# A change to a kernel

A Trainium2 kernel in Tile. Each change is traced through the code before it is run; then its result is given, and at the end why.

## The inputs

From the reference program:

~~~python
D_MODEL = 1024
BATCH = 1
SEQ = 1024
DEPTH = 2
DEC_BATCH = 8
DEC_SEQ = 8
PAST_LEN = 8192
PAGE_SIZE = 128
N_MIXERS = 2
N_CONV_LAYERS = (DEPTH + 1) // 2
N_SSM_LAYERS = DEPTH // 2
CONV_WIDTH = 31
GROUP_SIZE = 16
N_GROUPS = D_MODEL // GROUP_SIZE
STATE_DIM = 64
D_FF = int(math.ceil(8 * D_MODEL / 3 / 256)) * 256
EPS = 1e-6
DT_MIN = 1e-3
DT_MAX = 1e-1
kernel_name = "hybrid_conformer_conv_s5_decoder_step"
~~~

The reference program's inputs, by name, type and shape:

~~~text
x_prompt: float32 [1, 1024, 1024]
x_sample: float32 [8, 8, 1024]
cache_conv: float32 [1, 8, 30, 1024]
state_ssm_re: float32 [1, 8, 64, 64]
state_ssm_im: float32 [1, 8, 64, 64]
norm_mix: float32 [2, 1024]
norm_ffn: float32 [2, 1024]
norm_final: float32 [1024]
conv_w_pw1: float32 [1, 1024, 2048]
conv_b_pw1: float32 [1, 2048]
conv_w_dw: float32 [1, 31, 1024]
conv_b_dw: float32 [1, 1024]
conv_ln_g: float32 [1, 1024]
conv_ln_b: float32 [1, 1024]
conv_w_pw2: float32 [1, 1024, 1024]
ssm_lam_re: float32 [1, 64, 64]
ssm_lam_im: float32 [1, 64, 64]
ssm_log_dt: float32 [1, 64]
ssm_b_re: float32 [1, 64, 64, 16]
ssm_b_im: float32 [1, 64, 64, 16]
ssm_c_re: float32 [1, 64, 16, 64]
ssm_c_im: float32 [1, 64, 16, 64]
ssm_d: float32 [1, 1024]
ssm_w_glu: float32 [1, 1024, 2048]
ssm_b_glu: float32 [1, 2048]
ffn_w_gate: float32 [2, 1024, 2816]
ffn_w_up: float32 [2, 1024, 2816]
ffn_w_down: float32 [2, 2816, 1024]
~~~

## The kernel

This version passes the check below. Parts that the changes do not touch are left out, as marked.

~~~python
import math
from contextlib import ExitStack, contextmanager, nullcontext
import concourse.bass as bass
import concourse.tile as tile
from concourse import mybir
from concourse._compat import with_exitstack
F32 = mybir.dt.float32
F32R = mybir.dt.float32r
I32 = mybir.dt.int32
AF = mybir.ActivationFunctionType
ALU = mybir.AluOpType
P = 128
D = 1024
NFB = D // P
SEQ = 1024
NB, NS = 8, 8
L = 8
NCK = SEQ // L
NCOL = NB + NCK
NT = L * NCOL
# ... lines 21 to 27 left out
YLAG = 2
LAG = 2
LATE = 4
G, C, PS = 64, 16, 64
GF = P // C
GU = GF // 2
# ... lines 34 to 37 left out
TB = 68
CH = ((0, 408), (408, 408), (816, 272))
HT, QT = NT // 2, NT // 4
NPR, NKP = NFF // 2, NFB // 2
K_GM0, K_GF0, K_GM1, K_GF1, K_GFIN = 0, 8, 16, 24, 32
# ... lines 43 to 45 left out
K_GREP = K_DREP + G
K_BREP = K_GREP + G
# ... lines 48 to 53 left out
NK = K_RJ + P + L
@with_exitstack
def decoder_kernel(ctx: ExitStack, tc: tile.TileContext, A):
    nc = tc.nc
    V, S, PE, GP, SP = nc.vector, nc.scalar, nc.tensor, nc.gpsimd, nc.sync
    cpool = ctx.enter_context(tc.tile_pool(name="cpool", bufs=1))
# ... lines 60 to 64 left out
    dram = ctx.enter_context(tc.tile_pool(name="dram", bufs=1, space=bass.MemoryType.DRAM))
    cst = cpool.tile([P, NK], F32, name="cst")
    ident = cst[:, K_ID : K_ID + P]
    ones = cpool.tile([P, P], F32, name="ones")
    GP.memset(ones, 1.0)
    def big(name, dt=F32):
        return bpool.tile([P, NT], dt, tag="big", name=name)
    def claim(t):
        GP.memset(t[:, :1], 0.0)
    @contextmanager
    def later(n):
        at = tc.cur_priority
        tc.cur_priority = at + n
        yield
        tc.cur_priority = at
    def col(k, i=0):
        return cst[:, k + i : k + i + 1]
    def mm_bank(name):
        return psum.tile([P, 512], F32, tag="mm", name=name)
    def aux_bank(name):
        return paux.tile([P, 512], F32, tag="aux", name=name)
    def banks(name):
        return [mm_bank(f"{name}_{i}") for i in range(3)]
    def fetch_weight(src, name):
        w = wpool.tile([P, D], F32, tag="w", name=name, bufs=3)
        SP.dma_start(w, src)
        return w, name
    def split_weight(w, name, behind=None, ordered=False):
        wh = wpool.tile([P, D], F32R, tag="wg", name=f"{name}h", bufs=6)
# ... lines 94 to 96 left out
        wl = wpool.tile([P, D], F32R, tag="wg", name=f"{name}l", bufs=6)
        with tc.issue_after(behind.ins) if behind else nullcontext():
            V.tensor_sub(wl, w, wh.bitcast(F32))
        return wh, wl
    def load_weight(src, name, behind=None):
        return split_weight(*fetch_weight(src, name), behind)
    def product(ps, w, wcols, x, first, last, chunks=range(len(CH))):
        wh, wl = w[0][:, wcols], w[1][:, wcols]
        for i, (a, b) in enumerate(((wh, x[0]), (wh, x[1]), (wl, x[0]))):
            for c in chunks:
                o, n = CH[c]
                PE.matmul(ps[c][:, :n], a, b[:, o : o + n], start=first and i == 0, stop=last and i == 2)
    def kcols(k):
        return slice(k * P, (k + 1) * P)
    def split_scaled(x, gain, name):
        h = big(f"{name}h", F32R)
        tc.keep_in_program_order(S.activation(h, x, AF.Copy, scale=gain))
        lo = big(f"{name}l", F32R)
        V.scalar_tensor_tensor(lo, x, gain, h.bitcast(F32), op0=ALU.mult, op1=ALU.subtract)
        return h, lo
    def split(x, name):
        h = big(f"{name}h", F32R)
        S.activation(h, x, AF.Copy)
        lo = big(f"{name}l", F32R)
        V.tensor_sub(lo, x, h.bitcast(F32))
        return h, lo
    class sums:
        mm = out = root = dg = None
    def feature_sum(accs, o, n, scale, add, name):
        nb = n // TB
        ps = aux_bank(f"{name}ps")
        for c in range(nb):
            b = o + c * TB
            for i, acc in enumerate(accs):
                sums.mm = PE.matmul(
                    ps[:TB, c : c + 1], acc[:, b : b + TB], ones[:, 0:1], start=i == 0, stop=i == len(accs) - 1
                )
# ... lines 134 to 150 stand in the diff
                E.tensor_mul(q, q, t)
        return q
    def diagonal(q, o, n, name, place=big, E=V):
        dg = place(f"{name}dg")
        nb = n // TB
        sums.dg = E.tensor_mul(
            dg[:TB, :n].rearrange("p (c t) -> p c t", t=TB),
            ident[:TB, :TB].unsqueeze(1).to_broadcast([TB, nb, TB]),
            q[:, :nb].unsqueeze(2).to_broadcast([TB, nb, TB]),
        )
        return dg
    def spread(q, out, o, n, name, place=big, at=0, E=V):
        dg = diagonal(q, o, n, name, place, E)
        for i, (co, cn) in enumerate(CH):
            if o <= co < o + n:
                ps = aux_bank(f"{name}p{i}")
                PE.matmul(ps[:, :cn], ones[:TB], dg[:TB, co - o : co - o + cn], start=True, stop=True)
                S.activation(out[:, co - at : co - at + cn], ps[:, :cn], AF.Copy)
    def spread_steps(q, ps, o, n, name, E):
        dg = diagonal(q, o, n, name, E=E)
        for j in range(o // NCOL, (o + n) // NCOL):
            PE.matmul(
                ps[:, :NCOL],
                cst[:TB, K_RJ + L - j : K_RJ + L - j + P],
                dg[:TB, j * NCOL - o : (j + 1) * NCOL - o],
                start=o == HT and j == o // NCOL,
                stop=o == QT and j == (o + n) // NCOL - 1,
            )
    class SquareSum:
# ... lines 180 to 182 left out
        def add(self, x, fb, o=0, n=NT):
            c = slice(o, o + n)
            E = GP if self.pool(fb, o) else V
            if self.acc is None:
# ... lines 187 to 191 left out
            else:
                self.k += 1
                t = self.piece(f"{self.name}sq{self.k}")
                S.activation(t[:, :n], x[:, c], AF.Square)
                self.last = E.tensor_add(acc, acc, t[:, :n])
        def inv(self, o, n, E=V):
            nm = f"{self.name}_{o}"
            return inv_sqrt(feature_sum([self.acc], o, n, 1.0 / D, EPS, nm), nm, E)
    xt = []
    SP.dma_start(cst[:, :K_GFIN], A["cst"][:, :K_GFIN])
    first_w = []
    for fb in range(NFB):
        t = big(f"x{fb}")
        SP.dma_start(t, A["xT"][fb * P : (fb + 1) * P])
        xt.append(t)
        if fb < 2:
            first_w.append(fetch_weight(A["pw1"][fb * NFB], f"p{'vg'[fb]}0"))
    SP.dma_start(cst[:, K_GFIN:], A["cst"][:, K_GFIN:])
    silu = spool.tile([P, 1], F32, tag="silu", name="silu", bufs=1)
    GP.memset(silu, 0.0)
    S.activation(silu, silu, AF.Copy)
    xn = []
    for fb in range(NFB):
        xn.append(split_scaled(xt[fb], col(K_GM0, fb), f"c{fb}"))
# ... lines 216 to 218 left out
    for fb in (0, 1, 3, 5, 2, 4, 6, 7):
        t = accs[0] if fb == 2 else accs[1] if fb == 0 else big(f"r0sq{fb}")
        if fb in (0, 1, 3):
# ... lines 222 to 224 left out
        if fb in (1, 3, 5):
# ... lines 226 to 232 left out
    dg = big("rsdg")
# ... lines 234 to 236 left out
    prev = cpool.tile([TB, NT // TB], F32, name="prev")
    V.tensor_copy(prev, q)
    ssm = {}
    def ssm_parameters():
# ... lines 241 to 281 left out
        V.tensor_scalar(q, q, magic, None, op0=ALU.subtract)
# ... lines 283 to 296 left out
        V.tensor_scalar(fh, fh, 768.0, None, op0=ALU.subtract)
# ... lines 298 to 304 left out
        for lv in range(NLV):
            V.tensor_scalar(tr[:, lv * G : (lv + 1) * G], fh, float(L << lv), None, op0=ALU.mult)
        V.tensor_scalar(tq, tr, magic, None, op0=ALU.add)
        V.tensor_scalar(tq, tq, magic, None, op0=ALU.subtract)
        V.tensor_sub(tr, tr, tq)
        for lv in range(NLV):
            t = tr[:, lv * G : (lv + 1) * G]
            V.scalar_tensor_tensor(t, fl, float(L << lv), t, op0=ALU.mult, op1=ALU.add)
        V.tensor_scalar(tq, tr, magic, None, op0=ALU.add)
        V.tensor_scalar(tq, tq, magic, None, op0=ALU.subtract)
# ... lines 315 to 331 left out
        V.tensor_scalar(zsf, zsf, col(K_SIG), None, op0=ALU.mult)
# ... lines 333 to 336 left out
        V.tensor_scalar(nr, ar, 1.0, None, op0=ALU.subtract)
# ... lines 338 to 349 left out
        V.tensor_scalar(t1, cfi, col(K_KI), None, op0=ALU.mult)
        V.scalar_tensor_tensor(kcr, cfr, col(K_KR), t1, op0=ALU.mult, op1=ALU.add)
        V.tensor_scalar(t1, cfr, col(K_KI), None, op0=ALU.mult)
        V.scalar_tensor_tensor(kci, cfi, col(K_KR), t1, op0=ALU.mult, op1=ALU.subtract)
# ... lines 354 to 378 left out
        for nm in ("v1", "w1", "tt", "tc", "ts"):
            ssm[nm] = [dram.tile([P, D], F32, name=f"st_{nm}{fb}") for fb in range(NFB)]
# ... lines 381 to 396 left out
    def ssm_tables(pool, u):
        fb, half = u // 2, u % 2
        g0 = u * GU
        gs = slice(g0, g0 + GU)
# ... lines 401 to 434 left out
        shape = [P, GU, C, L + 1]
# ... lines 436 to 453 left out
        ps = aux_bank(f"kr{u}")
# ... lines 455 to 465 left out
        tv = tt[:, :512].rearrange("p (gc i) -> p gc i", i=L)
        V.tensor_scalar(tv, kv, col(K_MJ, 0), None, op0=ALU.mult)
# ... lines 468 to 472 left out
    def rotations(fb):
        gs = slice(fb * GF, (fb + 1) * GF)
        tcos, tsin, t1 = [big(f"rot{fb}_{i}") for i in range(3)]
        cv, sv, tmp = [t[:, :D].rearrange("p (g n) -> p g n", n=NCK) for t in (tcos, tsin, t1)]
        GP.tensor_copy(cv[:, :, 0], ssm["zc"][:, 0, gs])
        GP.tensor_copy(sv[:, :, 0], ssm["zs"][:, 0, gs])
        for lv in range(NLV):
            k = 1 << lv
            shp = [P, GF, k]
            ck = ssm["zc"][:, lv, gs].unsqueeze(2).to_broadcast(shp)
            sk = ssm["zs"][:, lv, gs].unsqueeze(2).to_broadcast(shp)
            c0, s0 = cv[:, :, :k], sv[:, :, :k]
            c1, s1 = cv[:, :, k : 2 * k], sv[:, :, k : 2 * k]
            ta = tmp[:, :, :k]
            GP.tensor_mul(c1, c0, ck)
            GP.tensor_mul(ta, s0, sk)
            GP.tensor_sub(c1, c1, ta)
            GP.tensor_mul(s1, s0, ck)
            GP.tensor_mul(ta, c0, sk)
            GP.tensor_add(s1, s1, ta)
        SP.dma_start(ssm["tc"][fb], tcos[:, :D])
        SP.dma_start(ssm["ts"][fb], tsin[:, :D])
# ... lines 495 to 512 left out
    def operand(out, n, spec, get, E, temp, EL=V):
# ... lines 514 to 520 left out
    def halfprod(ps, a, ac, an, b, first, last, subs=(0, 1), at=0):
        for i, (ah, bh) in enumerate(((0, 0), (0, 1), (1, 0))):
            for s in subs:
                bo = bh * HT + s * QT
                mm = PE.matmul(
# ... lines 526 to 534 left out
    class Mixed:
# ... lines 536 to 539 left out
        def temp(self, nm=""):
# ... lines 541 to 559 left out
        def combine(self, i, p):
# ... lines 561 to 564 left out
            E = V if p == NKP - 1 or p % 2 and i != 4 else GP
# ... lines 566 to 574 left out
        def after(self, i, last):
# ... lines 576 to 592 left out
    def ffn_up(layer, name, mixed, tp, temp, extra=None):
# ... lines 594 to 603 left out
        def seven(q, *works, first=False):
# ... lines 605 to 619 left out
            for i, share in shares.items():
                if first:
                    mixed.before(i)
                for (kind, c, done), raw in zip(works, raws):
                    nm = f"{name}{kind}{q}"
                    g = wpool.tile([P, D], F32R, tag="wg", name=f"{nm}a{i}", bufs=6)
                    operand(
                        g, 512, ASUM[i], raw.get, GP,
                        lambda: tp.tile([P, 512], F32, tag="ws", name=f"{nm}s{i}", bufs=2),
# ... lines 629 to 631 left out
                    for p in range(NKP):
                        mm = halfprod(ps, g, p * P, 512, comb[i, p], p == 0, p == NKP - 1)
                    for w, sign, begin, last in share:
                        for s in range(2):
# ... lines 636 to 638 left out
                            else:
                                evac = (V.tensor_add if sign > 0 else V.tensor_sub)(t, t, m)
# ... lines 641 to 649 left out
        for q in range(NPR):
            t0, t1 = big(f"{name}t{q}_0"), big(f"{name}t{q}_1")
            c = {"11": t0[:, :HT], "12": t0[:, HT:], "21": t1[:, :HT], "22": t1[:, HT:]}
            def gated(w):
                o = (int(w[1]) - 1) * HT
                r = mixed.ratio[:, o : o + HT]
                E = V if q == 0 and w == "21" else GP
# ... lines 657 to 662 left out
            if q > 0:
                evac = seven(q, gate)
# ... lines 665 to 673 left out
            else:
                evac = seven(q, up)
# ... lines 676 to 681 left out
    def ffn_down(layer, name, on_chunk, on_block, before_last, ws, bg, bs):
# ... lines 683 to 712 left out
        def operands(i, p):
            last = i == order[-1]
# ... lines 715 to 717 left out
                ga = wpool.tile([P, D], F32R, tag="wg", name=f"{name}da{i}_{p}", bufs=6)
# ... lines 719 to 722 left out
            nm = f"{name}d{i}_{p}"
            operand(
                ga, 512, ASUM[i], lambda w: raw("a", w, p, i), GP,
                lambda: ws.tile([P, 512], F32, tag="ws", name=f"{nm}s", bufs=2),
# ... lines 727 to 742 left out
        def done(j, w, o=None, n=HT):
# ... lines 744 to 801 left out
        for p in range(NPR):
            if p >= len(ops):
                ops.append(operands(i, p))
            for j in range(NJ):
                mm = halfprod([bank[j]], ops[p][0], j * P, 512, ops[p][1], p == 0, p == NPR - 1, (0,))
# ... lines 807 to 811 left out
        def end(j, s):
# ... lines 813 to 820 left out
        for j in range(NJ):
            with tc.issue_after(sums.mm.ins) if j == NJ - 1 else nullcontext():
                for p in range(NPR):
                    mm = halfprod([bank[j]], ops[p][0], j * P, 512, ops[p][1], p == 0, p == NPR - 1, (1,), 1)
# ... lines 825 to 842 left out
    yt, ln = [], {}
    with tc.tile_pool(name="conv", bufs=2) as cv:
        def pointwise(fb):
            if fb == 0:
                wv, wg = first_w
            else:
                wv = load_weight(A["pw1"][fb], f"pv{fb}", added if fb == 1 else ln["first"])
                wg = load_weight(A["pw1"][NFB + fb], f"pg{fb}", ln["first"])
            pv, pg = banks(f"pv{fb}"), banks(f"pg{fb}")
            if fb == 0:
                for k in range(NFB):
                    product(pv, wv, kcols(k), xn[k], k == 0, k == NFB - 1)
                    with tc.issue_after(summed.ins) if k == NFB - 2 else nullcontext():
                        product(pg, wg, kcols(k), xn[k], k == 0, k == NFB - 1)
            else:
                for p, w in ((pv, wv), (pg, wg)):
# ... lines 859 to 861 left out
            for p, (o, n) in zip(pv, CH):
                V.tensor_mul(v[:, o : o + n], p[:, :n], rs[:, o : o + n])
            for p, (o, n) in zip(pg, CH):
                m = V.tensor_mul(sg[:, o : o + n], p[:, :n], rs[:, o : o + n])
            ln.setdefault("first", m)
            S.activation(sg, sg, AF.Sigmoid, bias=col(K_B1G, fb))
            V.scalar_tensor_tensor(v, v, col(K_B1V, fb), sg, op0=ALU.add, op1=ALU.mult)
            return v
        def toeplitz(wr, fb, q):
            shp = [P, 2 * NM, C, L]
            t = cv.tile(shp, F32, tag="tz", name=f"tz{fb}_{q}", bufs=3)
            with tc.issue_after(squared.ins) if fb == 0 else nullcontext():
                ln["toeplitz", q] = (V if fb >= NFB - 2 and q % 2 else GP).tensor_mul(
                    t,
                    wr[:, q * 2 * NM : (q + 1) * 2 * NM].unsqueeze(2).to_broadcast(shp),
                    cst[:, K_MC : K_MC + C].unsqueeze(1).unsqueeze(3).to_broadcast(shp),
                )
            return t
        def relayout(fb, v):
            f0 = slice(fb * P, (fb + 1) * P)
            vj = v.rearrange("p (j n) -> p j n", n=NCOL)
            vs = dram.tile([P, L, NCK], F32, name=f"vs{fb}")
            SP.dma_start(vs, vj[:, :, NB:])
            u = big(f"u{fb}")
            uv = u[:, : GF * (PADC + NCK)].rearrange("p (g n) -> p g n", g=GF)
            GP.memset(uv[:, :, :PADC], 0.0)
            SP.dma_start(uv[:, :, PADC:], vs.rearrange("(g c) j n -> (c j) g n", g=GF))
            tail = cv.tile([P, L, 4], F32, tag="tail", name=f"tail{fb}")
            V.tensor_copy(tail, vj[:, :, NCOL - 4 :])
            SP.dma_start(A["vtail"][f0], tail)
            win = cv.tile([P, NB, WIN], F32, tag="win", name=f"win{fb}")
            SP.dma_start(win, A["cache"][f0])
            V.tensor_copy(win[:, :, HIST:].rearrange("p b j -> p j b"), vj[:, :, :NB])
            SP.dma_start(A["vwin"][f0], win)
            y = big(f"y{fb}")
            ysm = y.rearrange("p (j n) -> p j n", n=NCOL)[:, :, :NB].rearrange("p j b -> p b j")
            part = cv.tile([P, 2, NB, NS], F32, tag="part", name=f"part{fb}")
            for k in range(W):
                acc, x, tap = part[:, k % 2], win[:, :, k : k + NS], col(K_TAP, fb * W + k)
                if k < 2:
                    with tc.issue_after(ln["first"].ins) if fb < 2 else nullcontext():
                        V.tensor_scalar(acc, x, tap, None, op0=ALU.mult)
                else:
                    V.scalar_tensor_tensor(acc, x, tap, acc, op0=ALU.mult, op1=ALU.add)
            V.tensor_add(ysm, part[:, 0], part[:, 1])
            wr = cv.tile([P, GF * NM, L], F32, tag="wr", name=f"wr{fb}")
            SP.dma_start(wr, A["wrep"][fb])
            return uv, wr, y
        def depthwise(fb, uv, wr, y):
            yu = big(f"yu{fb}")
            yuv = yu[:, : GF * NCK].rearrange("p (g n) -> p g n", g=GF)
            ys = dram.tile([P, L, NCK], F32, name=f"ys{fb}")
            for h in range(2):
                ps = aux_bank(f"dw{fb}_{h}")
                for g in range(GU):
# ... lines 917 to 923 stand in the diff
                            start=m == 0,
                            stop=m == NM - 1,
                        )
# ... lines 927 to 939 stand in the diff
                )
                SP.dma_start(y.rearrange("p (j n) -> p j n", n=NCOL)[hp, :, NB:], ys[hp])
            return evac
        def prepare_late():
            dg = diagonal(ln["m"], 0, NT, "ls", E=GP)
            ps = aux_bank("ls")
            for j in range(L):
                PE.matmul(
                    ps[:, :NCOL],
                    cst[:TB, K_RJ + L - j : K_RJ + L - j + P],
                    dg[:TB, j * NCOL : (j + 1) * NCOL],
                    start=j == 0,
                    stop=j == L - 1,
                )
            ln["steps"] = big("cs")[:, :NCOL]
            S.activation(ln["steps"], ps[:, :NCOL], AF.Copy)
        def late_samples(fb):
            def sample(t):
                return t.rearrange("p (j n) -> p j n", n=NCOL)[:, :, :NB]
            y = sample(staged[fb][2])
            V.scalar_tensor_tensor(y, y, col(K_BDW, fb), sample(ln["c"]), op0=ALU.add, op1=ALU.subtract)
            sq = cv.tile([P, L, NB], F32, tag="lsq", name=f"lsq{fb}", bufs=1)
# ... lines 962 to 979 stand in the diff
                nb = NT // TB
                ln["whole"] = mm_bank("ln")
                for i, x in enumerate((ln["s"], ln["q"])):
                    for k in range(nb):
                        at = i * nb + k
                        PE.matmul(
                            ln["whole"][:TB, at : at + 1],
                            x[:, k * TB : (k + 1) * TB],
                            ones[:, 0:1],
# ... lines 989 to 1006 stand in the diff
            if fb < NFB - LATE:
                if fb == 0:
                    ln["s"] = big("lnsum")
                    V.tensor_scalar(ln["s"], yt[0], bias, None, op0=ALU.add)
                else:
                    V.scalar_tensor_tensor(ln["s"], yt[fb], bias, ln["s"], op0=ALU.add, op1=ALU.add)
                if fb < NFB - LATE - 1:
                    return
                ln["c"], ln["q"] = big("lnc"), big("lnsq")
                ln["m"] = feature_sum([ln["s"]], 0, NT, 2.0 / D, 0.0, "lc")
                spread(ln["m"], ln["c"], 0, NT, "lc")
                prepare_late()
                V.scalar_tensor_tensor(ln["s"], ln["c"], -float(NFB - LATE), ln["s"], op0=ALU.mult, op1=ALU.add)
                for k in range(fb + 1):
                    deviations(k)
            elif fb < NFB - 2:
                late_deviations(fb)
        def late_deviations(fb, o=0, n=NT):
            y, c = [t[:, o : o + n].rearrange("p (j n) -> p j n", n=NCOL)[:, :, NB:] for t in (yt[fb], ln["c"])]
            V.tensor_sub(y, y, c)
        def deviations(fb):
            V.scalar_tensor_tensor(yt[fb], yt[fb], col(K_BDW, fb), ln["c"], op0=ALU.add, op1=ALU.subtract)
            if fb == 0:
                S.activation(ln["q"], yt[fb], AF.Square)
            else:
                t = big(f"lnd{fb}")
                S.activation(t, yt[fb], AF.Square)
                V.tensor_add(ln["q"], ln["q"], t)
        staged = []
        for fb in range(NFB + LAG):
            if fb == 1:
                with later(400):
                    ssm_parameters()
            if 4 <= fb < 6:
                if fb == 4:
                    transpose_powers()
                replicate_powers((fb - 4) * C // 2, C // 2)
            if fb < NFB:
                staged.append(relayout(fb, pointwise(fb)))
            if 2 <= fb < NFB:
                rotations(fb - 2)
            if fb >= LAG:
                k = fb - LAG
                if k == NFB - LATE:
                    moments(k - 1)
                    for i in range(k, fb):
                        late_samples(i)
                if NFB - LATE <= k and fb < NFB:
                    late_samples(fb)
                evac = depthwise(k, *staged[k])
                yt.append(staged[k][2])
                if k > 0 and k != NFB - LATE:
                    with tc.issue_after(evac.ins):
                        moments(k - 1)
    with tc.tile_pool(name="lnp", bufs=2) as lp:
        def chunk_tile(tag, name, bufs=2):
            return lp.tile([P, CH[0][1]], F32, tag=tag, name=name, bufs=bufs)
        nb = NT // TB
        ps = ln["whole"]
        sm, var = [lp.tile([TB, nb], F32, tag="ls", name=f"ls{i}", bufs=2) for i in range(2)]
        V.tensor_scalar(sm, ps[:TB, :nb], 1.0 / D, None, op0=ALU.mult)
        V.tensor_scalar(var, ps[:TB, nb : 2 * nb], 1.0 / D, EPS, op0=ALU.mult, op1=ALU.add)
        tc.keep_in_program_order(S.activation(silu, silu, AF.Silu))
        for t, late in zip((sm, var), ln["sums"]):
# ... lines 1071 to 1097 stand in the diff
                if fb > 1:
                    with tc.issue_after(last[fb % 2].ins):
                        if fb >= NFB - 2:
                            late_deviations(fb, o, n)
                        V.tensor_mul(y, y, lr[:, :n])
                else:
                    V.tensor_mul(y, y, lr[:, :n])
                last[fb % 2] = V.tensor_sub(y, y, lm[:, :n])
                S.activation(y, y, AF.Silu, bias=col(K_LNB, fb), scale=col(K_LNG, fb))
# ... lines 1107 to 1123 stand in the diff
    with ExitStack() as st:
        tab, mix = [st.enter_context(tc.tile_pool(name=nm, bufs=2)) for nm in ("tab", "mix0")]
        ahead = 3
        p2w = [load_weight(A["pw2"][fb], f"pw2_{fb}") for fb in range(ahead)]
        p2p = [[None] * len(CH) for _ in range(ahead)]
        for ci in range(len(CH)):
            for fb in range(ahead):
                p2p[fb][ci] = mm_bank(f"p2_{fb}_{ci}")
            for k in range(NFB):
                for fb in range(ahead):
                    product(p2p[fb], p2w[fb], kcols(k), yn[k], k == 0, k == NFB - 1, (ci,))
# ... lines 1135 to 1147 stand in the diff
            t = xt[fb]
            w = load_weight(A["pw2"][fb], f"pw2_{fb}")
            ps = banks(f"p2_{fb}")
            for k in range(NFB):
                product(ps, w, kcols(k), yn[k], k == 0, k == NFB - 1)
            for p, (o, n) in zip(ps, CH):
                V.tensor_add(t[:, o : o + n], t[:, o : o + n], p[:, :n])
# ... lines 1155 to 1164 stand in the diff
        fb = turn[at]
        stash[fb] = {}
        for nm in ("v1", "w1", "tt", "tc", "ts"):
            if at >= 3 and nm in ("tc", "ts") or at == 1 and nm in ("tt", "tc", "ts"):
                t = wpool.tile([P, D], F32, tag="wg", name=f"ld_{nm}{fb}", bufs=6)
            elif at == 1:
                t = wpool.tile([P, D], F32, tag="w", name=f"ld_{nm}{fb}", bufs=3)
            else:
                t = big(f"ld_{nm}{fb}")
            SP.dma_start(t[:, :D], ssm[nm][fb])
            stash[fb][nm] = t
    hs = [dram.tile([P, L, NCOL], F32, name=f"hs{fb}") for fb in range(NFB)]
    rsu = cpool.tile([P, NCOL], F32, name="rsu")
    step_ps = []
    def store_x(fb, o, n):
        js = slice(o // NCOL, (o + n) // NCOL)
        SP.dma_start(hs[fb][:, js], xt[fb][:, o : o + n].rearrange("p (j n) -> p j n", n=NCOL))
    def step_scales(ss, o, n):
        E = V if o < HT else GP
        q = ss.inv(o, n, E)
        yield
        if not step_ps:
            step_ps.append(aux_bank("steps"))
        spread_steps(q, step_ps[0], o, n, f"steps{o}", E)
        V.tensor_copy(prev[:, o // TB : (o + n) // TB], q)
    with layer0:
        bg, bs = [layer0.enter_context(tc.tile_pool(name=nm, bufs=2)) for nm in ("bg0", "bs0")]
        ffn_down(0, "f0", step_scales, store_x, lambda: [load_stash(fb) for fb in range(2)], ws, bg, bs)
    su = {}
    def load_u(at):
        fb = turn[at]
        su[fb] = big(f"su{fb}").rearrange("p (g n) -> p g n", g=GF)
        return SP.dma_start(su[fb], hs[fb].rearrange("(g c) j n -> (c j) g n", g=GF))
    with tc.tile_pool(name="ssm", bufs=6) as sm:
        s0 = sm.tile([P, G, NB], F32, tag="s0", name="s0", bufs=1)
        pend = sm.tile([P, G, NB], F32, tag="pend", name="pend", bufs=1)
        fc = sm.tile([P, G], F32, tag="fc", name="fc", bufs=1)
        fs = sm.tile([P, G], F32, tag="fs", name="fs", bufs=1)
        def swapped(at):
            fb = turn[at]
            if at == 0:
                for h in range(2):
                    x = su[fb][:, h * GU : (h + 1) * GU]
                    V.tensor_mul(x, x, step_ps[0][:, :NCOL].unsqueeze(1).to_broadcast([P, GU, NCOL]))
                V.tensor_copy(rsu, step_ps[0][:, :NCOL])
            else:
                GP.tensor_mul(su[fb], su[fb], rsu.unsqueeze(1).to_broadcast([P, GF, NCOL]))
# ... lines 1212 to 1222 left out
        def state_inputs(fb, hf):
            st, uv = stash[fb], su[fb]
            pst = aux_bank(f"pq{fb}_{hf}")
            p1 = [mm_bank(f"p1_{fb}_{hf}_{pr}") for pr in range(2)]
            halves[fb, hf] = p1, pst
            for k in range(GU):
# ... lines 1229 to 1233 left out
                PE.matmul(
                    pst[:, k * NCK : (k + 1) * NCK],
                    st["v1x"][:, gl].rearrange("p h q -> p (h q)"),
                    uv[:, gl, NB:],
# ... lines 1238 to 1240 left out
        def states(fb, hf):
            st = stash[fb]
            p1, pst = halves[fb, hf]
            g0 = fb * GF + hf * GU
            gs = slice(g0, g0 + GU)
# ... lines 1246 to 1248 left out
            rot, rt, cw = [sm.tile([P, 576], F32, tag="r", name=f"r{fb}_{hf}_{i}") for i in range(3)]
# ... lines 1250 to 1252 left out
            cwv = cw[:, : GU * (NCOL + 1)].rearrange("p (g n) -> p g n", g=GU)
            swv = sw[:, : GU * (NCOL + 1)].rearrange("p (g n) -> p g n", g=GU)
            for pr in range(2):
                p1v = p1[pr][:, : 2 * NCOL].rearrange("p (g n) -> p g n", g=2)
                q = slice(pr * 2, pr * 2 + 2)
                V.tensor_mul(rotv[:, q], p1v[:, :, NB:], cosv[:, q])
                S.activation(pend[:, g0 + pr * 2 : g0 + pr * 2 + 2], p1v[:, :, :NB], AF.Copy)
            V.tensor_mul(rt[:, :512], pst, st["ts"][:, o : o + 512])
            V.tensor_add(rot[:, :512], rot[:, :512], rt[:, :512])
            for k in range(GU):
                V.tensor_tensor_scan(
                    rtv[:, k],
                    ssm["m8"][:, g0 + k : g0 + k + 1].to_broadcast([P, NCK]),
# ... lines 1266 to 1270 left out
            S.activation(cwv[:, :, :NB], s0[:, gs], AF.Copy)
            V.memset(cwv[:, :, NB : NB + 1], 0.0)
            V.memset(swv[:, :, : NB + 1], 0.0)
            V.tensor_mul(cwv[:, :, NB + 1 :], rtv, cosv)
            turned = V.tensor_mul(swv[:, :, NB + 1 :], rtv, sinv)
            S.activation(fc[:, gs], cwv[:, :, NCOL], AF.Copy)
            S.activation(fs[:, gs], swv[:, :, NCOL], AF.Copy)
            halves[fb, hf] = cwv, swv
            return turned
        def outputs(fb, hf, yu):
            st, uv = stash[fb], su[fb]
            cwv, swv = halves.pop((fb, hf))
            for pr in range(2):
                py = (mm_bank if pr == 0 else aux_bank)(f"py{fb}_{hf}_{pr}")
                pyv = py[:, : 2 * NCOL].rearrange("p (g n) -> p g n", g=2)
                for i in range(2):
                    k = pr * 2 + i
                    gl = hf * GU + k
                    gc = slice(gl * P, (gl + 1) * P)
                    PE.matmul(pyv[:, i], st["tt"][:, gc], uv[:, gl], start=True, stop=False)
                    PE.matmul(pyv[:, i], st["w1"][:, gc], cwv[:, k, :NCOL], start=False, stop=False)
                    PE.matmul(pyv[:, i], st["w1s"][:, gc], swv[:, k, :NCOL], start=False, stop=True)
                gl = hf * GU + pr * 2
                S.activation(yu[:, gl * NCOL : (gl + 2) * NCOL], py[:, : 2 * NCOL], AF.Gelu_apprx_tanh)
        gs = [dram.tile([P, L, NCOL], F32, name=f"gs{fb}") for fb in range(NFB)]
        def store_y(fb, yu):
# ... lines 1297 to 1304 stand in the diff
            GP.tensor_sub(lo, y, h.bitcast(F32))
            return h, lo
        first = load_u(0)
        swapped(0)
        with tc.issue_after(first.ins):
            load_u(1)
            SP.dma_start(s0, A["s0"])
            wg0 = fetch_weight(A["glu"][NFB], "gg0")
        swapped(1)
        wg0 = split_weight(*wg0)
        pg0 = banks("gg0")
        state_inputs(turn[0], 0)
        yn = {}
        for at, fb in enumerate(turn):
            if at + 2 < NFB:
# ... lines 1320 to 1326 stand in the diff
                if hf == 0:
                    state_inputs(fb, 1)
                elif at + 1 < NFB:
                    state_inputs(turn[at + 1], 0)
                outputs(fb, hf, yu)
            store_y(fb, yu)
            if at + 2 < NFB:
                swapped(at + 2)
            if at > 0:
                yn[turn[at - 1]] = halved(turn[at - 1], y)
# ... lines 1337 to 1343 stand in the diff
        V.tensor_add(fx, fx, fc)
        SP.dma_start(A["stp"], fx)
        s0x = sm.tile([P, G, NB], F32, tag="s0x", name="s0x", bufs=1)
        SP.dma_start(s0x, A["s0x"])
        shp = [P, G, NB]
        with tc.issue_after(turned.ins):
            V.tensor_mul(s0, s0, ssm["p8"].unsqueeze(2).to_broadcast(shp))
            V.tensor_mul(s0x, s0x, ssm["q8"].unsqueeze(2).to_broadcast(shp))
        V.tensor_add(s0, s0, s0x)
        V.tensor_add(s0, s0, pend)
        SP.dma_start(A["sts"], s0)
    layer1 = ExitStack()
    ws = layer1.enter_context(tc.tile_pool(name="ws1", bufs=2))
    with ExitStack() as st:
        up, mix = [st.enter_context(tc.tile_pool(name=nm, bufs=2)) for nm in ("up1", "mix1")]
        xt = []
        for fb in range(NFB):
# ... lines 1361 to 1371 stand in the diff
                    product(p, w, kcols(k), yn[k], k == turn[0], k == turn[-1])
            part(pv, wv, turn[:done])
            part(pg, wg, turn[done:])
            part(pv, wv, turn[done:])
            sg = big(f"gs_{fb}")
            for p, (o, n) in zip(pg, CH):
                S.activation(sg[:, o : o + n], p[:, :n], AF.Sigmoid, bias=col(K_BGG, fb))
            for p, (o, n) in zip(pv, CH):
                V.scalar_tensor_tensor(
                    sg[:, o : o + n], p[:, :n], col(K_BGV, fb), sg[:, o : o + n], op0=ALU.add, op1=ALU.mult
                )
            V.tensor_add(xt[fb], xt[fb], sg)
            if fb == 0:
                scale1 = big("scale1")
                spread(prev, scale1, 0, NT, "scale1")
                mixed = Mixed(1, K_GF1, "f1", scale1, mix, (0, 1, 2, 3))
            mixed.feed(fb)
        ffn_up(1, "f1", mixed, ws, lambda: up.tile([P, HT], F32, tag="u0", name="u0", bufs=6))
    def finish(ss, o, n):
        rs = big(f"fin{o}r")
        claim(rs)
        q = ss.inv(o, n)
        yield
        def place(nm):
            return fin.tile([P, HT], F32, tag="bs", name=nm, bufs=2)
        dg = diagonal(q, o, n, f"fin{o}", place)
        ps = aux_bank(f"fin{o}")
        PE.matmul(ps[:, :n], ones[:TB], dg[:TB, :n], start=True, stop=True)
        S.activation(rs[:, :n], ps[:, :n], AF.Copy)
        share = {HT: 4, HT + QT: NFB, 0: 5}.get(o, 1)
        w = 4 if o >= HT else 2
        yield
        for fb0 in range(0, NFB, w):
            y = big(f"o{fb0}_{o}")[:, : w * n].rearrange("p (f n) -> p f n", f=w)
            for k in range(w):
                fb = fb0 + k
                if fb < share:
                    S.activation(y[:, k], xt[fb][:, o : o + n], AF.Copy, scale=col(K_GFIN, fb))
                    GP.tensor_mul(y[:, k], y[:, k], rs[:, :n])
                else:
                    V.scalar_tensor_tensor(
                        y[:, k], xt[fb][:, o : o + n], col(K_GFIN, fb), rs[:, :n], op0=ALU.mult, op1=ALU.mult
                    )
            out = A["yT"][fb0 * P : (fb0 + w) * P, o : o + n].rearrange("(f p) n -> p f n", p=P)
            SP.dma_start(out, y)
            yield
    with layer1:
        bg, fin = [layer1.enter_context(tc.tile_pool(name=nm, bufs=2)) for nm in ("bg1", "bs1")]
        ffn_down(1, "f1", finish, None, None, ws, bg, fin)
_OUT = {
    "yT": (D, NT),
    "vtail": (D, L, 4),
    "vwin": (D, NB, WIN),
    "stp": (P, G),
    "sts": (P, G, NB),
}
def _layout(i):
# ... lines 1429 to 1431 left out
    xp = i["x_prompt"][0].reshape(NCK, L, D).transpose(2, 1, 0)
    xs = i["x_sample"].transpose(2, 1, 0)
    a["xT"] = np.concatenate([xs, xp], axis=2).reshape(D, NT)
    def blocks(w):
        k, n = w.shape
# ... lines 1437 to 1452 left out
    cst = np.zeros((P, NK), f32)
# ... lines 1454 to 1469 left out
        return np.repeat(v.reshape(G, C).T, L, axis=0)
# ... lines 1471 to 1526 left out
    for k, shape in _OUT.items():
# ... lines 1528 to 1533 left out
~~~

## The check

Each version is built for the chip and then run in the instruction-level simulator with its race detector on. The run must end, and the outputs must be finite and agree with the reference within bounds. A version can fail by a data race, a semaphore race, a deadlock, NaN or inf, wrong values, a read of memory that it has not written, or a refusal by the build. The simulator fills memory that was never written with NaN and refuses most reads of bytes that still belong to an earlier tile. Tile gives a tile its slot at its first write; tiles of one tag take their slots in the order in which the code first writes them, while other ready work may be reordered; a deadlock over slots is found when the kernel is built.

## Change 1, to the kernel above

~~~diff
--- before.py
+++ after.py
@@ -134,17 +134,15 @@
         s = spool.tile([TB, nb], F32, tag="st", name=f"{name}s", bufs=8)
         sums.out = V.tensor_scalar(s, ps[:TB, :nb], scale, add, op0=ALU.mult, op1=ALU.add)
         return s
-    def inv_sqrt(s, name, E=V, between=lambda: None):
+    def inv_sqrt(s, name, E=V):
         sh = list(s.shape)
         q, t = [spool.tile(sh, F32, tag="st", name=f"{name}{i}", bufs=8) for i in "qt"]
         V.tensor_scalar(q.bitcast(I32), s.bitcast(I32), -0.5, float(0x5F3759DF), op0=ALU.mult, op1=ALU.add)
         for _ in range(3):
             E.tensor_mul(t, q, s)
-            between()
             if E is V:
                 V.scalar_tensor_tensor(t, t, -0.5, q, op0=ALU.mult, op1=ALU.mult)
                 sums.root = V.scalar_tensor_tensor(q, t, 1.5, q, op0=ALU.add, op1=ALU.mult)
-                between()
             else:
                 E.tensor_mul(t, t, q)
                 E.tensor_scalar(t, t, -0.5, 1.5, op0=ALU.mult, op1=ALU.add)
@@ -917,7 +915,7 @@
                     if g % 2 == 0:
                         tz = toeplitz(wr, fb, h * 2 + g // 2)
                     for m in range(NM):
-                        PE.matmul(
+                        ln["dw"] = PE.matmul(
                             ps[:, g * P : (g + 1) * P],
                             tz[:, (g % 2) * NM + m].rearrange("p c i -> p (c i)"),
                             uv[:, h * GU + g, PADC - m : PADC - m + NCK],
@@ -927,13 +925,17 @@
                 if fb < NFB - LATE:
                     evac = S.activation(yu[:, h * 512 : (h + 1) * 512], ps, AF.Copy)
                 else:
+                    b = K_BREP + (fb - (NFB - LATE)) * GF + h * GU
+                    bias = [cst[:, b + g : b + g + 1] for g in range(GU)]
+                    pg = ps.rearrange("p (g n) -> p g n", g=GU)
+                    yg = yuv[:, h * GU : (h + 1) * GU]
+                    end = fb == NFB - 1 and h == 1
+                    if end:
+                        late_moments(fb, h, pg, bias)
                     for g in range(GU):
-                        b = K_BREP + (fb - (NFB - LATE)) * GF + h * GU + g
-                        gc = slice(g * NCK, (g + 1) * NCK)
-                        evac = S.activation(
-                            yuv[:, h * GU + g], ps[:, gc], AF.Identity, bias=cst[:, b : b + 1]
-                        )
-                    late_moments(fb, h, yuv[:, h * GU : (h + 1) * GU])
+                        evac = S.activation(yg[:, g], pg[:, g], AF.Identity, bias=bias[g])
+                    if not end:
+                        late_moments(fb, h, yg)
                 hp = slice(h * PS, (h + 1) * PS)
                 SP.dma_start(
                     ys[hp].rearrange("(g c) i n -> (c i) g n", g=GU), yuv[:, h * GU : (h + 1) * GU]
@@ -962,18 +964,26 @@
             S.activation(sq, y, AF.Square)
             for acc, x in (("s", y), ("q", sq)):
                 V.tensor_add(sample(ln[acc]), sample(ln[acc]), x)
-        def late_moments(fb, h, y):
+        def late_moments(fb, h, y, bias=None):
             first, last = fb == NFB - LATE and h == 0, fb == NFB - 1 and h == 1
             both = big(f"late{fb}_{h}")
             t, sq = both[:, : GU * NCOL], both[:, GU * NCOL :]
             tv = t.rearrange("p (g n) -> p g n", g=GU)
             GP.memset(tv[:, :, :NB], 0.0)
-            V.tensor_sub(tv[:, :, NB:], y, ln["steps"][:, NB:].unsqueeze(1).to_broadcast([P, GU, NCK]))
+            if bias is not None:
+                for g in range(GU):
+                    V.scalar_tensor_tensor(
+                        tv[:, g, NB:], y[:, g], bias[g], ln["steps"][:, NB:], op0=ALU.add, op1=ALU.subtract
+                    )
+            else:
+                V.tensor_sub(tv[:, :, NB:], y, ln["steps"][:, NB:].unsqueeze(1).to_broadcast([P, GU, NCK]))
             S.activation(sq, t, AF.Square)
             if first:
                 ln["late"] = both
-            elif not last:
-                V.tensor_add(ln["late"], ln["late"], both)
+            else:
+                for o in (0, GU * NCOL):
+                    c = slice(o, o + GU * NCOL)
+                    V.tensor_add(ln["late"][:, c], ln["late"][:, c], both[:, c])
             if fb < NFB - 1:
                 return
             if not last:
@@ -989,18 +999,21 @@
                             start=True,
                             stop=True,
                         )
-                ln["sums"] = [[mm_bank(f"late{s}_{i}") for i in range(2)] for s in range(2)]
-                both = ln["late"]
+                return
+            ln["scale"] = big("scale0")
+            with tc.issue_after(ln["toeplitz", 2].ins), tc.issue_after(ln["dw"].ins):
+                spread(prev, ln["scale"], 0, NT, "scale0", E=GP)
+            ln["sums"] = [[mm_bank(f"late{s}_{i}") for i in range(2)] for s in range(2)]
             for s, banks in enumerate(ln["sums"]):
                 for i in range(2):
                     for g in range(GU):
                         o = (s * GU + g) * NCOL + i * TB
                         PE.matmul(
                             banks[i][:TB, :L],
-                            both[:, o : o + TB],
+                            ln["late"][:, o : o + TB],
                             cst[:, K_MJ : K_MJ + L],
-                            start=not last and g == 0,
-                            stop=last and g == GU - 1,
+                            start=g == 0,
+                            stop=g == GU - 1,
                         )
         def moments(fb):
             bias = col(K_BDW, fb)
@@ -1071,27 +1084,25 @@
             tv = t.rearrange("p (j i) -> p i j", i=2)
             for i in range(2):
                 V.scalar_tensor_tensor(tv[:, i], late[i][:TB, :L], 1.0 / D, tv[:, i], op0=ALU.mult, op1=ALU.add)
-        def scales(o, n, var, sm, between):
-            sq = lp.tile(list(sm.shape), F32, tag="lm", name=f"lm{o}", bufs=2)
-            V.tensor_mul(sq, sm, sm)
-            V.tensor_sub(var, var, sq)
-            between()
-            q = inv_sqrt(var, f"lv{o}", between=between)
-            V.tensor_mul(sm, sm, q)
+        sq = lp.tile([TB, nb], F32, tag="lm", name="lm", bufs=1)
+        V.tensor_mul(sq, sm, sm)
+        V.tensor_sub(var, var, sq)
+        root = inv_sqrt(var, "lv")
+        V.tensor_mul(sm, sm, root)
+        def scales(o, n):
             out = []
-            for nm, t in (("r", q), ("m", sm)):
+            for nm, t in (("r", root), ("m", sm)):
                 out.append(chunk_tile(f"ln{nm}", f"ln{nm}{o}", 2))
-                spread(t, out[-1], o, n, f"l{nm}{o}", lambda x: chunk_tile("dg", x), o)
+                b = t[:, o // TB : (o + n) // TB]
+                spread(b, out[-1], o, n, f"l{nm}{o}", lambda x: chunk_tile("dg", x), o)
             return out
-        with tc.issue_after(ln["toeplitz", 2].ins):
-            for fb in range(NFB - 2, NFB):
-                rotations(fb)
         yn = [(big(f"n{fb}h", F32R), big(f"n{fb}l", F32R)) for fb in range(NFB)]
         def apply(o, n, lr, lm):
             c = slice(o, o + n)
             def low(fb):
                 h, lo = yn[fb]
-                V.tensor_sub(lo[:, c], yt[fb][:, c], h[:, c].bitcast(F32))
+                E = GP if fb % 2 else V
+                lows[E] = E.tensor_sub(lo[:, c], yt[fb][:, c], h[:, c].bitcast(F32))
             last = [None, None]
             for fb in range(NFB):
                 y = yt[fb][:, c]
@@ -1107,17 +1118,16 @@
                 S.activation(yn[fb][0][:, c], y, AF.Copy)
                 if fb > 0:
                     low(fb - 1)
-                yield
             low(NFB - 1)
-        work = iter(())
-        for o, n in CH:
-            b = slice(o // TB, (o + n) // TB)
-            pair = scales(o, n, var[:, b], sm[:, b], lambda: next(work, None))
-            for _ in work:
-                pass
-            work = apply(o, n, *pair)
-        for _ in work:
-            pass
+        lows = {}
+        pairs = [scales(*CH[0])]
+        for i, (o, n) in enumerate(CH):
+            if i + 1 < len(CH):
+                pairs.append(scales(*CH[i + 1]))
+            apply(o, n, *pairs[i])
+        with tc.issue_after(lows[GP].ins):
+            for fb in range(NFB - 2, NFB):
+                rotations(fb)
     xt = []
     layer0 = ExitStack()
     ws = layer0.enter_context(tc.tile_pool(name="ws0", bufs=2))
@@ -1135,13 +1145,11 @@
             if ci == 0:
                 for fb in range(NFB):
                     xt.append(big(f"xr{fb}"))
-                    SP.dma_start(xt[fb], A["xT"][fb * P : (fb + 1) * P])
+                    loaded = SP.dma_start(xt[fb], A["xT"][fb * P : (fb + 1) * P])
             for fb in range(ahead):
                 o, n = CH[ci]
                 V.tensor_add(xt[fb][:, o : o + n], xt[fb][:, o : o + n], p2p[fb][ci][:, :n])
-        scale0 = big("scale0")
-        spread(prev, scale0, 0, NT, "scale0")
-        mixed = Mixed(0, K_GF0, "f0", scale0, mix, (0, 1, 2))
+        mixed = Mixed(0, K_GF0, "f0", ln["scale"], mix, (0, 1, 2))
         for fb in range(ahead):
             mixed.feed(fb)
         for fb in range(ahead, NFB):
@@ -1155,10 +1163,11 @@
             mixed.feed(fb)
         def tables(f, after):
             if TU <= f < NU + TU:
-                with tc.issue_after(after.ins):
+                with tc.issue_after(after.ins), tc.issue_after(loaded.ins):
                     for _ in ssm_tables(tab, f - TU):
                         pass
-        ffn_up(0, "f0", mixed, ws, lambda: tab.tile([P, 576], F32, tag="b", name="u0", bufs=5)[:, :HT], tables)
+        with tc.issue_after(loaded.ins):
+            ffn_up(0, "f0", mixed, ws, lambda: tab.tile([P, 576], F32, tag="b", name="u0", bufs=5)[:, :HT], tables)
     stash = {}
     turn = [*range(1, NFB, 2), *range(0, NFB, 2)]
     def load_stash(at):
@@ -1297,8 +1306,7 @@
             S.dma_start(gs[fb].rearrange("(g c) i n -> (c i) g n", g=GF), yu.rearrange("p (g n) -> p g n", g=GF))
         def load_y(fb):
             y = big(f"sy{fb}")
-            SP.dma_start(y.rearrange("p (j n) -> p j n", j=L), gs[fb])
-            return y
+            return y, SP.dma_start(y.rearrange("p (j n) -> p j n", j=L), gs[fb])
         def halved(fb, y):
             h, lo = big(f"g{fb}h", F32R), big(f"g{fb}l", F32R)
             S.activation(h, y, AF.Copy)
@@ -1320,7 +1328,7 @@
                 load_u(at + 2)
                 load_stash(at + 2)
             if at > 0:
-                y = load_y(turn[at - 1])
+                y, _ = load_y(turn[at - 1])
             yu = big(f"syu{fb}")
             for hf in range(2):
                 turned = states(fb, hf)
@@ -1337,7 +1345,8 @@
             if at >= YLAG:
                 k = turn[at - YLAG]
                 product(pg0, wg0, kcols(k), yn[k], at == YLAG, False)
-        yn[turn[-1]] = halved(turn[-1], load_y(turn[-1]))
+        y, loaded = load_y(turn[-1])
+        yn[turn[-1]] = halved(turn[-1], y)
         fx = sm.tile([P, G], F32, tag="fx", name="fx", bufs=1)
         for i in range(2):
             V.tensor_copy(fx[i * PS : (i + 1) * PS], fs[(1 - i) * PS : (2 - i) * PS])
@@ -1361,11 +1370,12 @@
             t = big(f"xg{fb}")
             SP.dma_start(t, hs[fb].rearrange("p j n -> p (j n)"))
             xt.append(t)
-            wv = load_weight(A["glu"][fb], f"gv{fb}")
-            if fb == 0:
-                wg, pg, done = wg0, pg0, NFB - YLAG
-            else:
-                wg, pg, done = load_weight(A["glu"][NFB + fb], f"gg{fb}"), banks(f"gg{fb}"), 0
+            with tc.issue_after(loaded.ins) if fb == 1 else nullcontext():
+                wv = load_weight(A["glu"][fb], f"gv{fb}")
+                if fb == 0:
+                    wg, pg, done = wg0, pg0, NFB - YLAG
+                else:
+                    wg, pg, done = load_weight(A["glu"][NFB + fb], f"gg{fb}"), banks(f"gg{fb}"), 0
             pv = banks(f"gv{fb}")
             def part(p, w, ks):
                 for k in ks:
~~~

### Trace

1. Hunks in order.
- inv_sqrt loses `between`.
- depthwise stores `ln["dw"]`. For fb≥4 it builds a bias list and views `pg` and `yg`, and for fb=7, h=1 it calls `late_moments` on PSUM before the Identity copies.
- late_moments gains a `bias` path, adds every block into `ln["late"]` by halves, spreads `prev` into `ln["scale"]` (tags big and aux), and makes each sum bank a single group of four matmuls.
- LN computes one `root` for all 16 columns (tags ls, lm, st). `scales` becomes a slice spread.
- `apply` loses its yield, `low` alternates GP and V, and the last two rotations move after apply.
- The residual DMA is kept as `loaded`, scale0 is taken from `ln["scale"]`, and ffn_up sits behind `loaded`.
- load_y returns a pair, and the layer-1 weights of fb=1 are issued behind the last load.

2. inv_sqrt. Does a printed caller still pass `between`? The only one was `inv_sqrt(var, f"lv{o}", between=between)`, which is replaced by `inv_sqrt(var, "lv")`. `SquareSum.inv` passes three positional arguments, the third being E. `sums.root` is still set. The call in lines 226 to 232 is left out.

3. The PSUM read by Vector. `pg = ps.rearrange("p (g n) -> p g n", g=GU)` views 512 columns as 4×128. For g=0 the instruction has `y[:, 0]` [P,128] in PSUM, `bias[0]` [P,1] in cst and `ln["steps"][:, NB:]`, which is 136−8=128 columns in SBUF. That is one tensor input from PSUM; the Trainium skill's PSUM page says that a second one would be read as zeros, and that pointer scalars do not count. The output `tv[:, g, NB:]` is 128 columns of fp32 SBUF. The value is (y+bias)−steps, which is what Identity with bias followed by tensor_sub gave. For h=1, b = K_BREP+3·8+4, the old index with g added afterwards. Legal and equal.

4. Both V and ACT now read the bank dw7_1. Can they collide? The PSUM page warns that reads against reads collide too. Both are accesses to one tile, and Tile serializes same-bank pairs of two engines. The start of each g's group at m=0 is unchanged, and all reads follow the last matmul.

5. Accumulation by hand. fb=4, h=0: `ln["late"] = both`. fb=4, h=1: the else branch adds columns 0..543 and 544..1087. Middle, fb=6, h=0: the same. fb=7, h=0: adds, then `whole` is written and `return` is taken. fb=7, h=1: adds, skips `if not last`, and reaches the sums. Eight blocks in total. The old form added seven into late and let the eighth enter through a second set of matmuls in the same group, so the sum is the same. Sum columns: s=0, g=0, i=0 gives o=0; s=1, g=3, i=1 gives 7·136+68=1020, ending at 1088=NT. All are written: the 8 sample columns by memset, the rest by V, and the squares by ACT over all 544. Each bank runs start g=0, stop g=3 with nothing between, so `first_mm` cannot clear a sibling group.

6. `spread(prev, ln["scale"], 0, NT, "scale0", E=GP)`. Is prev written, and not yet changed? `V.tensor_copy(prev, q)` runs before conv; the next printed write is in step_scales, later. The GP product reads ident, prev and dg, all SBUF, so GP has no PSUM operand. dg[:68,:1088] is filled as 16×68 and CH covers 0..1087 in widths 408, 408, 272, each within one bank. `ln["scale"]` is therefore wholly written. bpool is not the conv pool, since `big` is used after conv closes, so the tile survives until Mixed.

7. Slots for that spread: could the aux banks lock? dw7_1 is held until the Identity copies, which are written after the three scale0 banks. The aux count is left out. With two slots, p0 takes the free one and returns it after its ACT copy. Even if p1 had to have dw7_1's slot, the Identity copies need dw7_1, cst and the end of Vector's reads of that bank, all written before scale0, and yu is already owned from h=0, so they are ready work ahead of p1's copy. No instruction holding the bank waits on p1.

8. issue_after at this place: `ln["toeplitz", 2]` was last set at fb=7, q=2, where q%2=0, so it is a GP instruction; `ln["dw"]` is the last matmul of dw7_1. Both are earlier in code, and neither depends on scale0. The edges bind the GP product and the PE products only, so no cycle forms.

9. mm banks: whole plus four late banks, the same count as before, in first-write order whole and then late. The p2 banks come after and wait for the V reads in the LN loop, which need nothing from p2. The order holds.

10. LN statistics. sm and var are [68,16]; the late terms go in before `sq`. Then var−sm², root, sm·root over 16 columns; columnwise this is the old arithmetic. Slices for scales: 0:6, 6:12, 12:16, and `q[:, :nb]` wants 6, 6, 4. The output is indexed `co - at` with at=o, so 0..n. root sits in st with 8 buffers, and no spread allocates st.

11. Chunk slots. Tags lnr and lnm have 2 each. Order: scales 0, scales 1, apply 0, scales 2, apply 1, apply 2. scales(2) needs chunk 0's slot, whose last readers are in apply 0, already written in code. dg has 2 slots and each is freed by its matmul. No waiting loop.

12. apply as a plain function: is a yield left over? Printed lines from `if fb > 1` to the Silu contain none, and the diff removes the one at the end. `lows` is bound before the first call. `low` on GP writes F32R from SBUF inputs, as does `halved`'s GP subtraction. `lows[GP]` after the last chunk is low(7), odd, so GP. The raw late_deviations of fb 6 and 7 still precede the multiply by lr in each chunk.

13. Moved rotations. Their big tiles now follow the yn tiles and precede xr. The number of big slots is left out. Live at that point: yt 8, yn 16, scale 1, lnc 1; yt and lnc free when apply ends, and the rotations wait only for low(7), which needs no rotation tile. Conv, with 16 xn tiles plus y, u, v and the sums, held a comparable load. tc and ts for fb 6 and 7 go to DRAM before load_stash reads them. No cycle follows from printed lines.

14. `loaded`. First binding: the last xr DMA, read by ffn_up's block and by `tables` during that call. The rebinding at load_y comes after ffn_up has returned. Nested edges to one earlier SP instruction add order only. xr tiles wait for slots from yt or rotations, both earlier in code, not from ffn_up.

15. load_y: both printed callers unpack, and halved gets the tile. At fb=1, the SP fetches follow the last load_y, which needs gs from an ACT-queue store earlier in code. wv, wg, pg and done are assigned on both branches.

16. Space: lm goes from two tiles of 24 bytes to one of 64, small; no other pool grows in printed lines.

17. Weighing. No certain fault was met. The riskiest new access is Vector's read of dw7_1 beside the ACT copies, closed by steps 3 and 4 (`pg[:, g]` as the sole PSUM tensor input, same tile). What remains is slot pressure on big with scale0 living longer and rotations later, where the counts are unseen. The forecast is a pass.

Verdict before the run: it passes the check (chance of passing: 86 in 100).

### Result

The version passed the check.

## Why change 1 passed

A near version read memory that it had not written, or went out of bounds:

~~~text
RuntimeError: Attempt to read data for sbuf tensor lnr816_3395 (id: 280) accessed memory that's potentially conflicting with
  - part6_2485 (line 896, id: 190)
  - part7_2903 (line 896, id: 226)
~~~

From that version to this one (the hunks that bear on the fault; 7 others are left out):

~~~diff
--- before.py
+++ after.py
@@ -1109,11 +1121,9 @@
             low(NFB - 1)
         lows = {}
-        pairs = []
+        pairs = [scales(*CH[0])]
         for i, (o, n) in enumerate(CH):
-            if i < 2:
-                pairs.append(scales(*CH[i]))
+            if i + 1 < len(CH):
+                pairs.append(scales(*CH[i + 1]))
             apply(o, n, *pairs[i])
-            if i == 0:
-                pairs.append(scales(*CH[2]))
         with tc.issue_after(lows[GP].ins):
             for fb in range(NFB - 2, NFB):
~~~

What the near version broke was the pairing of scale tiles with chunks. Here `pairs = [scales(*CH[0])]`, then each trip but the last appends `scales(*CH[i + 1])` before `apply(o, n, *pairs[i])`, so pairs[0], pairs[1] and pairs[2] belong to chunks 0, 1 and 2. Each `spread` writes columns 0 to n−1 of its tile, and `apply` reads `lr[:, :n]` with the same n.

The near version appended `scales(*CH[2])` at the end of trip 0, before trip 1 appended `scales(*CH[1])`. Its list became chunks 0, 2, 1. Trip 1 then ran `apply(408, 408, ...)` with chunk 2's tile `lnr816`, of which only 272 columns had been written. The read `lr[:, :n]` covered 408, so columns 272 to 407 were never written and the bytes still counted as the earlier `part6` and `part7` tiles of the conv pool. The message names exactly those tiles.

The deciding rule comes from the check, which refuses a read of bytes that still belong to an earlier tile, as the message shows. With the mix-up hidden, chunk 2 would also have been scaled with chunk 1's tiles, which is not run.

The trace in hindsight. The forecast was right. Steps 10 and 11 came nearest: step 10 has each tile written "so 0..n", and step 11 lists "scales 0, scales 1, apply 0, scales 2, apply 1, apply 2", which gives the right append order. Neither checks that `pairs[i]` belongs to chunk i, and step 17 named the Vector read of dw7_1 as riskiest instead. No conclusion that the forecast rests on is false. Step 6 has one slip: it lists `dg` among what the GP product reads, while `dg` is that product's output; it is in SBUF all the same, so the conclusion holds. Steps 7 and 13 leaned on slot counts in left-out lines, and step 13's "comparable load" was a guess; the pass shows that the build found no slot deadlock. Nothing about the chip is settled by it.

To carry over. When a loop that fills a list of per-chunk tiles ahead of use is reordered, write out which chunk sits at each list index on every trip, and compare the width written in that tile with the width read, above all for the shorter last chunk.
